# Tail of the expert phase: the last expert's down projection, combine and output stores split into four column blocks, with a new down-weight layout

A Trainium2 kernel in Tile, reviewed for correctness before it was run.

## The reference

~~~python
import jax, jax.numpy as jnp
from jax import lax
import numpy as np
D_MODEL = 2048
BATCH = 1
SEQ = 256
DEPTH = 1
MIX_WIDTH = D_MODEL
HGRN_WIDTH = MIX_WIDTH // 2
HGRN_DK = 128
HGRN_HEADS = HGRN_WIDTH // HGRN_DK
HGRN_DV = HGRN_WIDTH // HGRN_HEADS
HGRN_CHUNK = 64
MLA_WIDTH = MIX_WIDTH - HGRN_WIDTH
MLA_V_DIM = 128
MLA_HEADS = MLA_WIDTH // MLA_V_DIM
MLA_NOPE = 128
MLA_ROPE = 64
MLA_QK = MLA_NOPE + MLA_ROPE
Q_LORA = D_MODEL // 4
KV_LORA = D_MODEL // 8
ATTN_BLOCK = 128
ROPE_BASE = 10000.0
IN_COLS = 4 * HGRN_WIDTH + Q_LORA + KV_LORA + MLA_ROPE
N_GROUPS = 4
EXPERTS_PER_GROUP = 8
N_EXPERTS = N_GROUPS * EXPERTS_PER_GROUP
TOP_K_IN_GROUP = 2
D_EXPERT = D_MODEL // 4
MOE_BLOCK = 256
EPS = 1e-6
kernel_name = "hymba_hgrn2_mla_hmoe_adaln"
def _rmsnorm(x, g):
    xf = x.astype(jnp.float32)
    y = xf * lax.rsqrt(jnp.mean(xf * xf, axis=-1, keepdims=True) + EPS)
    return (y * g.astype(jnp.float32)).astype(x.dtype)
def _modulate(h, shift, scale):
    return h * (1 + scale[:, None, :]) + shift[:, None, :]
def _rope(x, positions):
    inv_freq = ROPE_BASE ** (-jnp.arange(0, MLA_ROPE, 2, dtype=jnp.float32) / MLA_ROPE)
    ang = positions.astype(jnp.float32)[..., None] * inv_freq
    cos = jnp.cos(ang)[:, :, None, :]
    sin = jnp.sin(ang)[:, :, None, :]
    xf = x.astype(jnp.float32)
    x1, x2 = xf[..., : MLA_ROPE // 2], xf[..., MLA_ROPE // 2:]
    out = jnp.concatenate([x1 * cos - x2 * sin, x2 * cos + x1 * sin], axis=-1)
    return out.astype(x.dtype)
def _hgrn2_chunked(q, f_logit, v, lb):
    B, S = q.shape[0], q.shape[1]
    C = HGRN_CHUNK
    N = S // C
    f = lb + (1.0 - lb) * jax.nn.sigmoid(f_logit.astype(jnp.float32))
    log_f = jnp.log(f)
    k = 1.0 - f
    qf = q.astype(jnp.float32) * HGRN_DK ** -0.5
    vf = v.astype(jnp.float32)
    def chunks(t):
        return t.reshape(B, N, C, t.shape[2], t.shape[3]).transpose(0, 3, 1, 2, 4)
    qc, kc, vc, lfc = chunks(qf), chunks(k), chunks(vf), chunks(log_f)
    b = jnp.cumsum(lfc, axis=3)
    b_last = b[..., C - 1:C, :]
    b_mid = b[..., C // 2 - 1:C // 2, :]
    q_in = qc * jnp.exp(b - b_mid)
    k_in = kc * jnp.exp(b_mid - b)
    A = jnp.einsum('bhnqd,bhnkd->bhnqk', q_in, k_in)
    causal = jnp.tril(jnp.ones((C, C), dtype=bool))
    A = jnp.where(causal, A, 0.0)
    o_intra = jnp.einsum('bhnqk,bhnkv->bhnqv', A, vc)
    U = jnp.einsum('bhnkd,bhnkv->bhndv', kc * jnp.exp(b_last - b), vc)
    decay = jnp.exp(b_last[..., 0, :])
    def step(state, xs):
        d, u = xs
        return d[..., None] * state + u, state
    s0 = jnp.zeros((B, q.shape[2], HGRN_DK, v.shape[3]), jnp.float32)
    _, s_prev = lax.scan(step, s0, (jnp.moveaxis(decay, 2, 0), jnp.moveaxis(U, 2, 0)))
    s_prev = jnp.moveaxis(s_prev, 0, 2)
    o_inter = jnp.einsum('bhnqd,bhndv->bhnqv', qc * jnp.exp(b), s_prev)
    o = o_intra + o_inter
    return o.transpose(0, 2, 3, 1, 4).reshape(B, S, q.shape[2], v.shape[3])
def _causal_block_attention(q, k, v):
    B, H, S, dqk = q.shape
    dv = v.shape[-1]
    nb = S // ATTN_BLOCK
    scale = dqk ** -0.5
    qb = q.reshape(B, H, nb, ATTN_BLOCK, dqk).transpose(2, 0, 1, 3, 4)
    k_pos = jnp.arange(S)
    neg = jnp.finfo(jnp.float32).min
    def one_block(args):
        qblk, blk = args
        s = jnp.einsum('bhqd,bhkd->bhqk', qblk, k).astype(jnp.float32) * scale
        q_pos = blk * ATTN_BLOCK + jnp.arange(ATTN_BLOCK)
        s = jnp.where(k_pos[None, :] <= q_pos[:, None], s, neg)
        p = jax.nn.softmax(s, axis=-1)
        return jnp.einsum('bhqk,bhkv->bhqv', p.astype(v.dtype), v)
    out = lax.map(one_block, (qb, jnp.arange(nb)))
    return out.transpose(1, 0, 3, 2, 4).reshape(B, S, H, dv)
def _hier_moe(h, w_group, b_group, w_router, b_router, w_gate, w_up, w_down):
    B, S, D = h.shape
    T = B * S
    xt = h.reshape(T, D)
    g_logits = (xt @ w_group).astype(jnp.float32) + b_group.astype(jnp.float32)
    g_prob = jax.nn.softmax(g_logits, axis=-1)
    g_sel = jnp.argmax(g_logits, axis=-1)
    p_group = jnp.take_along_axis(g_prob, g_sel[:, None], axis=-1)[:, 0]
    e_logits = ((xt @ w_router).astype(jnp.float32) + b_router.astype(jnp.float32))
    e_logits = e_logits.reshape(T, N_GROUPS, EXPERTS_PER_GROUP)
    e_in = jnp.take_along_axis(e_logits, g_sel[:, None, None], axis=1)[:, 0]
    top_val, top_idx = lax.top_k(e_in, TOP_K_IN_GROUP)
    weights = p_group[:, None] * jax.nn.softmax(top_val, axis=-1)
    expert_ids = g_sel[:, None] * EXPERTS_PER_GROUP + top_idx
    A = T * TOP_K_IN_GROUP
    e_flat = expert_ids.reshape(A).astype(jnp.int32)
    w_flat = weights.reshape(A)
    tok = jnp.arange(A, dtype=jnp.int32) // TOP_K_IN_GROUP
    counts = jax.ops.segment_sum(jnp.ones((A,), jnp.int32), e_flat, num_segments=N_EXPERTS)
    padded = ((counts + MOE_BLOCK - 1) // MOE_BLOCK) * MOE_BLOCK
    pad_end = jnp.cumsum(padded)
    pad_start = pad_end - padded
    start = jnp.cumsum(counts) - counts
    order = jnp.argsort(e_flat)
    e_sorted = e_flat[order]
    dest_sorted = pad_start[e_sorted] + (jnp.arange(A, dtype=jnp.int32) - start[e_sorted])
    dest = jnp.zeros((A,), jnp.int32).at[order].set(dest_sorted.astype(jnp.int32))
    n_blocks = -(-A // MOE_BLOCK) + N_EXPERTS
    R = n_blocks * MOE_BLOCK
    x_buf = jnp.zeros((R, D), xt.dtype).at[dest].set(xt[tok])
    blk_start = jnp.arange(n_blocks, dtype=jnp.int32) * MOE_BLOCK
    blk_e = jnp.minimum(jnp.searchsorted(pad_end, blk_start, side='right'), N_EXPERTS - 1)
    def expert_block(args):
        xb, e = args
        hid = jax.nn.silu(xb @ w_gate[e]) * (xb @ w_up[e])
        return hid @ w_down[e]
    y_buf = lax.map(expert_block, (x_buf.reshape(n_blocks, MOE_BLOCK, D), blk_e)).reshape(R, D)
    contrib = y_buf[dest] * w_flat[:, None].astype(y_buf.dtype)
    y = jax.ops.segment_sum(contrib, tok, num_segments=T)
    return y.reshape(B, S, D)
def setup_inputs(seed: int = 0) -> dict:
    key = jax.random.key(seed)
    ks = jax.random.split(key, 24)
    L = DEPTH
    def w(k, shape, fan_in, mult=1.0):
        return jax.random.normal(k, shape, jnp.float32) * (mult * fan_in ** -0.5)
    def gain(k, shape):
        return 1.0 + 0.02 * jax.random.normal(k, shape, jnp.float32)
    x = jax.random.normal(ks[0], (BATCH, SEQ, D_MODEL), jnp.float32)
    c = jax.random.normal(ks[1], (BATCH, D_MODEL), jnp.float32)
    offsets = jax.random.randint(ks[2], (BATCH, 1), 0, 512, dtype=jnp.int32)
    positions = offsets + jnp.arange(SEQ, dtype=jnp.int32)[None, :]
    return {
        "x": x,
        "c": c,
        "positions": positions,
        "w_ada": w(ks[3], (L, D_MODEL, 6 * D_MODEL), D_MODEL, 0.5),
        "b_ada": 0.01 * jax.random.normal(ks[4], (L, 6 * D_MODEL), jnp.float32),
        "norm1_g": gain(ks[5], (L, D_MODEL)),
        "w_in": w(ks[6], (L, D_MODEL, IN_COLS), D_MODEL),
        "hgrn_lb_logits": 1.0 + 0.1 * jax.random.normal(ks[7], (L + 1, HGRN_WIDTH), jnp.float32),
        "hgrn_onorm_g": gain(ks[8], (L, HGRN_DV)),
        "q_a_norm_g": gain(ks[9], (L, Q_LORA)),
        "w_q_up": w(ks[10], (L, Q_LORA, MLA_HEADS * MLA_QK), Q_LORA),
        "kv_a_norm_g": gain(ks[11], (L, KV_LORA)),
        "w_kv_up": w(ks[12], (L, KV_LORA, MLA_HEADS * (MLA_NOPE + MLA_V_DIM)), KV_LORA),
        "q_norm_g": gain(ks[13], (L, MLA_QK)),
        "k_norm_g": gain(ks[14], (L, MLA_QK)),
        "attn_onorm_g": gain(ks[15], (L, MLA_V_DIM)),
        "w_out": w(ks[16], (L, MIX_WIDTH, D_MODEL), MIX_WIDTH),
        "norm2_g": gain(ks[17], (L, D_MODEL)),
        "w_group": w(ks[18], (L, D_MODEL, N_GROUPS), D_MODEL),
        "b_group": 0.01 * jax.random.normal(ks[19], (L, N_GROUPS), jnp.float32),
        "w_router": w(ks[20], (L, D_MODEL, N_EXPERTS), D_MODEL),
        "b_router": 0.01 * jax.random.normal(ks[21], (L, N_EXPERTS), jnp.float32),
        "w_gate": w(ks[22], (L, N_EXPERTS, D_MODEL, D_EXPERT), D_MODEL),
        "w_up": w(jax.random.fold_in(ks[22], 1), (L, N_EXPERTS, D_MODEL, D_EXPERT), D_MODEL),
        "w_down": w(ks[23], (L, N_EXPERTS, D_EXPERT, D_MODEL), D_EXPERT),
    }
def reference(x, c, positions, w_ada, b_ada, norm1_g, w_in, hgrn_lb_logits, hgrn_onorm_g,
              q_a_norm_g, w_q_up, kv_a_norm_g, w_kv_up, q_norm_g, k_norm_g, attn_onorm_g,
              w_out, norm2_g, w_group, b_group, w_router, b_router, w_gate, w_up, w_down):
    B, S, D = x.shape
    lb_all = jnp.cumsum(jax.nn.softmax(hgrn_lb_logits.astype(jnp.float32), axis=0), axis=0)
    c_act = jax.nn.silu(c)
    split_idx = [HGRN_WIDTH, 2 * HGRN_WIDTH, 3 * HGRN_WIDTH, 4 * HGRN_WIDTH,
                 4 * HGRN_WIDTH + Q_LORA, 4 * HGRN_WIDTH + Q_LORA + KV_LORA]
    for l in range(DEPTH):
        mod = c_act @ w_ada[l] + b_ada[l]
        sh1, sc1, g1, sh2, sc2, g2 = jnp.split(mod, 6, axis=-1)
        h = _modulate(_rmsnorm(x, norm1_g[l]), sh1, sc1)
        proj = h @ w_in[l]
        hq, hf, hi, hg, q_a, kv_a, k_pe = jnp.split(proj, split_idx, axis=-1)
        def heads_a(t):
            return t.reshape(B, S, HGRN_HEADS, HGRN_DK)
        lb = lb_all[l].reshape(HGRN_HEADS, HGRN_DK)
        o_a = _hgrn2_chunked(heads_a(hq), heads_a(hf), heads_a(hi), lb).astype(x.dtype)
        o_a = _rmsnorm(o_a, hgrn_onorm_g[l]) * jax.nn.silu(heads_a(hg))
        o_a = o_a.reshape(B, S, HGRN_WIDTH)
        qh = (_rmsnorm(q_a, q_a_norm_g[l]) @ w_q_up[l]).reshape(B, S, MLA_HEADS, MLA_QK)
        kv = (_rmsnorm(kv_a, kv_a_norm_g[l]) @ w_kv_up[l]).reshape(B, S, MLA_HEADS, MLA_NOPE + MLA_V_DIM)
        k_nope, v = kv[..., :MLA_NOPE], kv[..., MLA_NOPE:]
        kh = jnp.concatenate(
            [k_nope, jnp.broadcast_to(k_pe[:, :, None, :], (B, S, MLA_HEADS, MLA_ROPE))], axis=-1)
        qh = _rmsnorm(qh, q_norm_g[l])
        kh = _rmsnorm(kh, k_norm_g[l])
        qh = jnp.concatenate([qh[..., :MLA_NOPE], _rope(qh[..., MLA_NOPE:], positions)], axis=-1)
        kh = jnp.concatenate([kh[..., :MLA_NOPE], _rope(kh[..., MLA_NOPE:], positions)], axis=-1)
        o_b = _causal_block_attention(qh.transpose(0, 2, 1, 3), kh.transpose(0, 2, 1, 3),
                                      v.transpose(0, 2, 1, 3))
        o_b = _rmsnorm(o_b, attn_onorm_g[l]).reshape(B, S, MLA_WIDTH)
        mix = jnp.concatenate([o_a, o_b], axis=-1) @ w_out[l]
        x = x + g1[:, None, :] * mix
        h2 = _modulate(_rmsnorm(x, norm2_g[l]), sh2, sc2)
        y = _hier_moe(h2, w_group[l], b_group[l], w_router[l], b_router[l],
                      w_gate[l], w_up[l], w_down[l])
        x = x + g2[:, None, :] * y
    return x
_drawn_inputs = setup_inputs
def setup_inputs(seed=0):
    import zlib
    import numpy as np
    out = dict(_drawn_inputs(seed))
    spreads = {}
    factors = {'b_ada': 3.888,
     'norm1_g': 7.026,
     'hgrn_lb_logits': 3.502,
     'hgrn_onorm_g': 8.0,
     'q_a_norm_g': 8.0,
     'kv_a_norm_g': 8.0,
     'q_norm_g': 8.0,
     'k_norm_g': 8.0,
     'attn_onorm_g': 7.709,
     'norm2_g': 6.153,
     'b_group': 8.0,
     'b_router': 54.562}
    for name, (base, spread) in spreads.items():
        noise = np.random.default_rng([zlib.crc32(name.encode()), seed]).standard_normal(out[name].shape)
        drawn = base * np.exp(spread * noise) if base else spread * noise
        out[name] = __import__('jax').numpy.asarray(drawn.astype(out[name].dtype))
    for name, factor in factors.items():
        out[name] = (out[name] * factor).astype(out[name].dtype)
    return out
~~~

## The kernel before

This version passed the check below.

Parts that the change does not touch are left out, as marked.

~~~python
from contextlib import ExitStack
import numpy as np
import concourse.bass as bass
import concourse.tile as tile
from concourse import mybir
from concourse._compat import with_exitstack
F32 = mybir.dt.float32
F32R = mybir.dt.float32r
I32 = mybir.dt.int32
AF = mybir.ActivationFunctionType
OP = mybir.AluOpType
AX = mybir.AxisListType
PSUM = bass.MemoryType.PSUM
P = 128
D = 2048
RING, NARENA, NTEMP, NSPLIT, RING2 = 4, 14, (8, 6), 4, 2
SPREAD = (1, 4, 7, 5, 5, 2, 0, 0, 0, 2, 1, 1, 0)
EARLY = {33: 1}
HEAD = 2
AHEAD = 3
T = 256
NE = 32
SL = 32
EPS = 1e-6
MAGIC = 12582912.0
NEG = -3.0e38
C_ID, C_TRI64, C_ONE, C_TRI, C_MASK, C_IOTA, C_IOTM, C_FREQ, C_RESET = (
    0, 128, 256, 384, 512, 768, 800, 832, 864)
C_W = 1120
P_C, P_N1, P_N2, P_QA, P_KVA, P_QN, P_KN, P_HO, P_AO, P_LB, P_BA = (
    0, 16, 32, 48, 52, 54, 55, 56, 57, 58, 74)
P_W = 138
R_QPE, R_KPE, R_B = 0, 64, 128
R_W = 164
@with_exitstack
def tile_hybrid_layer(ctx, tc, A, out):
    nc = tc.nc
    V, S, G, PE = nc.vector, nc.scalar, nc.gpsimd, nc.tensor
    cpool = ctx.enter_context(tc.tile_pool(name="consts", bufs=1))
    small = ctx.enter_context(tc.tile_pool(name="small", bufs=5))
    ringA = ctx.enter_context(tc.tile_pool(name="ringA", bufs=RING))
    arena = ctx.enter_context(tc.tile_pool(name="arena", bufs=NARENA))
    psum = ctx.enter_context(tc.tile_pool(name="psum", bufs=1, space=PSUM))
    late = ExitStack()
    ctx.enter_context(late)
    dram = ctx.enter_context(tc.tile_pool(name="dram", bufs=1, space=bass.MemoryType.DRAM))
    tmp_stack = ExitStack()
    split_stack = ExitStack()
    splits = split_stack.enter_context(tc.tile_pool(name="splits", bufs=NSPLIT, side="right"))
    temps = tmp_stack.enter_context(tc.tile_pool(name="temps", bufs=1))
    uid = [0]
    def nm(s):
        uid[0] += 1
        return f"{s}_{uid[0]}"
    def big(shape, name, dt=F32):
        return arena.tile(shape, dt, tag="s", name=nm(name))
    def tmp(shape, name, dt=F32):
        large = int(np.prod(shape[1:])) > 512
        return temps.tile(shape, dt, tag="s" if large else "h", bufs=NTEMP[not large], name=nm(name))
    def sm(n, name="sm"):
        return small.tile([P, n], F32, tag=f"sm{n}", bufs=5 if n < 32 else 3 if n == 64 else 1, name=nm(name))
    def pm(name="pm"):
        return psum.tile([P, 512], F32, tag="m", bufs=3, name=nm(name))
    def pw(name="pw"):
        return psum.tile([P, 512], F32, tag="w", bufs=4, name=nm(name))
    def bc(ap, shape):
        return ap.to_broadcast(shape)
    cst = cpool.tile([P, C_W], F32, name="cst")
    pc = cpool.tile([P, P_W], F32, name="pc")
    pr = cpool.tile([P, R_W], F32, name="pr")
    pos_i = cpool.tile([P, 2], I32, name="pos_i")
    nc.sync.dma_start(pc, A["pcol"])
    nc.sync.dma_start(pos_i, A["pos"])
    ident = cst[:, C_ID:C_ID + 128]
    ones = cst[:, C_ONE:C_ONE + 128]
    tri64 = cst[:, C_TRI64:C_TRI64 + 128]
    reset = cst[:, C_RESET:C_RESET + 256]
    tri = cst[:, C_TRI:C_TRI + 128]
    mask2 = cst[:, C_MASK:C_MASK + 256]
    iota = cst[:, C_IOTA:C_IOTA + 32]
    iotm = cst[:, C_IOTM:C_IOTM + 32]
    pairs = [(2, 3), (4, 5), (6, 7), (8, 9), (0, 1)]
    ad1 = [("ad1", h, c) for h in range(2) for c in range(2)]
    adt = [("adt", kt) for kt in range(4, 16)]
    mods = [("ada", b, ch) for b in ("g1", "sh2", "sc2", "g2") for ch in range(8)]
    last = [[("win", 3, (0, 1))], [("qup", 0), ("kvup", 0), ("win", 3, (2, 3))], [("win", 3, (4, 5))],
            [("qup", 1), ("kvup", 1), ("win", 3, (6, 7))], [("win", 3, (8, 9))]]
    last += [[("wout", 0, j)] for j in range(4)]
    items = ad1[:2]
    def merge(ws, bs):
        done = 0
        for i, w in enumerate(ws):
            items.append(w)
            want = min(len(bs), -(-(i + 1) * len(bs) // len(ws)))
            items.extend(bs[done:want])
            done = want
    merge([("wh", 0, p) for p in pairs], ad1[2:])
    merge([("wh", 1, p) for p in pairs], adt[:4])
    for q in range(1, 3):
        merge([("win", q, p) for p in pairs], adt[4 * q:4 * q + 4])
    late_mods = iter(mods)
    items = [x for i, it in enumerate(items) for x in [it] + [next(late_mods) for _ in range(EARLY.get(i, 0))]]
    for ws, n in zip(last + [[("wout", 1, j)] for j in range(4)], SPREAD):
        items += ws + [next(late_mods) for _ in range(n)]
    g2 = list(late_mods)
    experts = [(k, e, q) for e in range(NE) for k, q in (("gu", 0), ("gu", 1), ("gu", 2), ("gu", 3), ("dn", 0), ("dn", 1))]
    items += experts[:HEAD] + g2 + experts[HEAD:]
    index = {it: i for i, it in enumerate(items)}
    def source(it):
        k = it[0]
        if k == "ad1":
            return A["w_ada_1"][it[1], it[2]], 4096
        if k == "adt":
            return A["w_ada_t"][it[1] - 4], 4096
        if k == "wh":
            if it[2] == (0, 1):
                return A["w_in_1h"][it[1]], 1664
            return A["w_in_h"][it[1], it[2][0] // 2 - 1], 2048
        if k == "ada":
            return A["w_ada"][("g1", "sh2", "sc2", "g2").index(it[1]), it[2]], 4096
        if k == "win":
            if it[2] == (0, 1):
                return A["w_in_1"][it[1] - 1], 3328
            return A["w_in"][it[1] - 1, it[2][0] // 2 - 1], 4096
        if k == "qup":
            return A["w_q_up"][it[1]], 3072
        if k == "kvup":
            return A["w_kv_up"][it[1]], 2048
        if k == "wout":
            return A["w_out"][1 - it[1], it[2]], 4096
        if k == "gu":
            return A["w_gu"][it[1], it[2]], 4096
        return A["w_down"][it[1], it[2]], 4096
    ring = {"next": 0, "cap": [[ringA, RING, 0]], "tile": {}, "limit": len(items)}
    def ring_fill():
        while ring["next"] < ring["limit"]:
            slot = next((c for c in ring["cap"] if c[2] < c[1]), None)
            if slot is None:
                return
            slot[2] += 1
            i = ring["next"]
            src, cols = source(items[i])
            t = slot[0].tile([P, 4096], F32, tag="w", name=nm("wch"))
            nc.sync.dma_start(t[:, :cols], src)
            ring["tile"][i] = (t, slot)
            ring["next"] = i + 1
    def ring_get(it):
        i = index[it]
        assert i in ring["tile"], ("ring order", it, items[ring["next"]])
        return ring["tile"][i][0]
    def ring_done(it):
        t, slot = ring["tile"].pop(index[it])
        slot[2] -= 1
        ring_fill()
    def log_exp_tables(inst):
        load = S.preload_act_table_set("natural_log_exp_and_others")
        tc.add_manual_dep(load.ins, inst.ins.name, mybir.DependencyInfo(mybir.DependencyClass.NoSync, mybir.DependencyReason.DATA),
                          reason="tables")
    def rsqrt(ms, n):
        l = sm(n)
        S.activation(l, ms, AF.Ln)
        y = sm(n)
        S.activation(y, l, AF.Exp, scale=-0.5)
# ... lines 164 to 169 left out
    gate = cpool.tile([P, D], F32, name="gate")
# ... lines 171 to 174 left out
    for j in range(4):
        nc.sync.dma_start(xx[j], A["x"][:, :, 512 * j:512 * j + 512])
    ring["limit"] = 1
    ring_fill()
    brows = big([P, 2, 512], "brows")
    nc.scalar.dma_start(brows[0:128:32], A["b_g"].rearrange("b (j c) -> j b c", j=4))
    nc.sync.dma_start(cst, A["cst"])
    ring["limit"] = len(items)
    ring_fill()
    S.dma_start(pr, A["prow"])
    ca = cpool.tile([P, 16], F32, name="ca")
    cin = pc[:, P_C:P_C + 16]
    one_row = cpool.tile([1, P], F32, name="one_row")
    V.memset(one_row, 1.0)
    for h in range(4):
        ps = pm("pc")
        PE.matmul(ps, one_row, crow[h // 2][:, 512 * (h % 2):512 * (h % 2) + 512], start=True, stop=True)
        g = gate[:, 512 * h:512 * h + 512]
        S.activation(g, ps, AF.Sigmoid)
        V.tensor_mul(g, g, ps)
# ... lines 195 to 197 left out
    rows = cpool.tile([P, 512], F32, name="rows")
    sh1 = cpool.tile([P, 16], F32, name="sh1")
    a1 = cpool.tile([P, 16], F32, name="a1")
    sh2 = cpool.tile([P, 16], F32, name="sh2")
    a2 = cpool.tile([P, 16], F32, name="a2")
    def ad1_chunk(h, c):
        w = ring_get(("ad1", h, c))
        if c == 0:
            acc["1"] = psum.tile([P, 512], F32, tag="a", bufs=1, name=nm("pad1"))
            V.memset(acc["1"], 0.0)
        for i in range(8):
            j, kt = i % 4, 8 * c + i
            PE.matmul(acc["1"][32 * j:32 * j + 1, :], ca[:, kt:kt + 1], w[:, 512 * i:512 * i + 512],
                      start=kt < 4, stop=kt >= 12)
        ring_done(("ad1", h, c))
        if c == 0:
            return
        S.activation(rows, acc["1"], AF.Copy)
        ps = pm("pcol1")
        for n in range(4):
            PE.matmul(ps[:, n:n + 1], rows[:, 128 * n:128 * n + 128], ones[:, 0:1], start=True, stop=True)
        mod_shift(sh1[:, 2 * h:2 * h + 2], ps[:, 0:2], P_BA + 2 * h, 2)
        mod_scale(a1[:, 2 * h:2 * h + 2], ps[:, 2:4], P_BA + 16 + 2 * h, P_N1 + 2 * h, 2)
    def adt_chunk(i):
        w = ring_get(("adt", i))
        r = sm(2, "adt")
        for k in range(2):
            wk = w[:, 2048 * k:2048 * k + 2048]
            with tc.high_priority(-120):
                V.scalar_tensor_tensor(wk, wk, 1.0, gate, op0=OP.mult, op1=OP.mult, accum_out=r[:, k:k + 1])
        ring_done(("adt", i))
        mod_shift(sh1[:, i:i + 1], r[:, 0:1], P_BA + i, 1)
        mod_scale(a1[:, i:i + 1], r[:, 1:2], P_BA + 16 + i, P_N1 + i, 1)
# ... lines 231 to 235 left out
    def ada_chunk(b, ch):
        w = ring_get(("ada", b, ch))
        if ch == 0:
            acc[b] = psum.tile([P, 512], F32, tag="a", bufs=1, name=nm("pada"))
            V.memset(acc[b], 0.0)
        for k in range(2):
            kt = 2 * ch + k
            for j in range(4):
                o = D * k + 512 * j
                PE.matmul(acc[b][32 * j:32 * j + 1, :], ca[:, kt:kt + 1], w[:, o:o + 512], start=kt == 0, stop=kt == 15)
        ring_done(("ada", b, ch))
        if ch == 7:
            ada_end(b)
    def ada_end(b):
        if b in ("g1", "g2"):
# ... lines 251 to 255 left out
            d = dram.tile([4, 512], F32, name=nm("grow"))
            nc.scalar.dma_start(d, brow[0:128:32, :])
            nc.scalar.dma_start(gate, d.rearrange("j c -> (j c)")[None].to_broadcast([P, D]))
        else:
            S.activation(rows, acc[b], AF.Copy)
            pt = pm("pcol")
            for i in range(4):
                PE.transpose(pt[:, 128 * i:128 * i + 128], rows[:, 128 * i:128 * i + 128], ident)
            t = sm(16)
            V.tensor_copy(t.rearrange("p (j s) -> p s j", j=4), pt.rearrange("p (s q) -> p s q", s=4)[:, :, 0:128:32])
            if b == "sh2":
                mod_shift(sh2, t, P_BA + 32, 16)
# ... lines 268 to 287 left out
    rope = cpool.tile([P, 2, 2, 32], F32, name="rope")
    cos, sin = rope[:, 0], rope[:, 1]
    def rotary():
# ... lines 291 to 294 left out
        TWO_PI = 2.0 * np.pi
# ... lines 296 to 313 left out
    def make_h(p):
        q, r = divmod(p, 2)
        if r == 0:
            act[q] = (big([P, 4, 256], "hhi", F32R), big([P, 4, 256], "hlo", F32R))
        hi, lo = act[q]
        h32 = tmp([P, 2, 256], "h32")
        ps = pm("pxT")
        for i in range(2):
            for t in range(2):
                c = 256 * i + 128 * t
                d0 = 128 * (2 * r + i)
                PE.transpose(ps[:, c:c + 128], xx[q][:, t, d0:d0 + 128], ident)
        for i in range(2):
            kt = 2 * p + i
            S.activation(h32[:, i], ps[:, 256 * i:256 * i + 256], AF.Identity, scale=a1[:, kt:kt + 1],
                         bias=sh1[:, kt:kt + 1])
        sl = slice(2 * r, 2 * r + 2)
        S.activation(hi[:, sl], h32, AF.Copy)
        V.tensor_sub(lo[:, sl], h32, hi[:, sl])
    lbc = cpool.tile([P, 16], F32, name="lbc")
# ... lines 334 to 346 left out
    def dense(wt, ncol, kts, lhs, end, turned=False):
        ps = [pw("pacc") for _ in range(2)]
        for i, kt in enumerate(kts):
            w = wt[:, i * ncol:i * ncol + ncol]
            s = splits.tile([P, 2, 512], F32R, tag="s", name=nm("split"))
# ... lines 352 to 355 left out
            if turned:
                for h in range(4):
                    c = slice(128 * h, 128 * h + 128)
                    o = ps[h // 2][:, 256 * (h % 2):256 * (h % 2) + 256]
                    PE.matmul(o, s[:, 0, c], hi, start=first and h % 2 == 0, stop=False, skip_group_check=True)
                    PE.matmul(o, s[:, 0, c], lo, start=False, stop=False, skip_group_check=True)
                    PE.matmul(o, s[:, 1, c], hi, start=False, stop=stop, skip_group_check=True)
                continue
            for t in range(2):
                c = slice(128 * t, 128 * t + 128)
                o = ps[t][:, :ncol]
                PE.matmul(o, hi[:, c], s[:, 0, :ncol], start=first, stop=False)
# ... lines 368 to 370 left out
    def w_in(it):
        k, q, ns = it
        wt = ring_get(it)
        kts = range(4 * q, 4 * q + 4) if k == "win" else range(2 * q, 2 * q + 2)
        fresh = kts[0] == 0
# ... lines 376 to 511 left out
    ss2 = cpool.tile([P, 8], F32, name="ss2")
# ... lines 513 to 518 left out
    def router_weights():
# ... lines 520 to 531 left out
        rb = cpool.tile([P, 36], F32, name="rb")
# ... lines 533 to 555 left out
    def mla_pre():
# ... lines 557 to 568 left out
        M["sskpe"] = cpool.tile([P, 2], F32, name="sskpe")
# ... lines 570 to 591 left out
        kr = cpool.tile([P, 2, 64], F32, name="kr")
# ... lines 593 to 600 left out
    M = {}
# ... lines 602 to 614 left out
    def mla(g):
# ... lines 616 to 639 left out
        for t in range(2):
            V.tensor_scalar(ss[:, 24 + 4 * t:28 + 4 * t], ss[:, 8 + 4 * t:12 + 4 * t],
                            M["sskpe"][:, t:t + 1], None, op0=OP.add)
        ring_done(("qup", g))
        ring_done(("kvup", g))
        ms = sm(16)
        V.tensor_add(ms[:, 0:8], ss[:, 0:8], ss[:, 16:24])
# ... lines 647 to 665 left out
        for t in range(2):
            for x, dst, gn in ((qn, qT, P_QN), (kn, kT, P_KN)):
                ps = pm("pqk")
                for h in range(4):
                    PE.transpose(ps[:, 128 * h:128 * h + 128], x[:, t, 128 * h:128 * h + 128], ident)
                S.activation(dst[:, t], ps, AF.Copy, scale=pc[:, gn:gn + 1])
            ps = pm("ppe")
            for i in range(2):
                PE.transpose(ps[:, 128 * i:128 * i + 128], qr[:, t, 2 * i:2 * i + 2], ident)
                PE.transpose(ps[:, 256 + 128 * i:384 + 128 * i], kp[:, t, 128 * i:128 * i + 128], ident)
            for r0 in range(2):
                V.tensor_copy(qz[64 * r0:64 * r0 + 64, t, r0::2, :],
# ... lines 678 to 683 left out
        for t, hs in ((0, (0, 1, 2, 3)), (1, (0, 1)), (1, (2, 3))):
            nk = t + 1
            n = len(hs)
            ps = pm("psc")
            for a, h in enumerate(hs):
                for k in range(nk):
                    c = 128 * (nk * a + k)
                    PE.matmul(ps[:, c:c + 128], qT[:, t, 128 * h:128 * h + 128], kT[:, k, 128 * h:128 * h + 128],
                              start=True, stop=False)
                    PE.matmul(ps[:, c:c + 128], qz[:, t, h], kpT[:, k, 128 * (h // 2):128 * (h // 2) + 128],
                              start=False, stop=True)
            s = tmp([P, n, 128 * nk], "s")
            V.scalar_tensor_tensor(s, ps.rearrange("p (a b) -> p a b", a=n), scale,
# ... lines 697 to 700 left out
            for a, h in enumerate(hs):
                S.activation(s[:, a], s[:, a], AF.Exp, bias=mx[:, a:a + 1],
                             accum_out=den[:, 4 * t + h:4 * t + h + 1])
            ps = pm("ppT")
            sf = s.rearrange("p a b -> p (a b)")
            for i in range(4):
                PE.transpose(ps[:, 128 * i:128 * i + 128], sf[:, 128 * i:128 * i + 128], ident)
            pT = tmp([P, 512], "pT")
            V.tensor_copy(pT, ps)
            if po[t] is None:
                po[t] = pm("pov")
            for a, h in enumerate(hs):
                for k in range(nk):
# ... lines 714 to 722 left out
        V.tensor_mul(o4, o4, bc(r[:, :, None], [P, 8, 128]))
        hi, lo = big([P, 4, 256], "mhi", F32R), big([P, 4, 256], "mlo", F32R)
        mixT[2 + g] = (hi, lo)
        for t in range(2):
            ps = pm("pmt")
            for h in range(4):
                PE.transpose(ps[:, 128 * h:128 * h + 128], o[:, t, 128 * h:128 * h + 128], ident)
            mix_out(ps, pc[:, P_AO:P_AO + 1], hi, lo, t)
    def close_temps():
        nonlocal moe
        tmp_stack.close()
        ringB = late.enter_context(tc.tile_pool(name="ringB", bufs=RING2))
        moe = late.enter_context(tc.tile_pool(name="moe", bufs=2))
        ring["cap"].append([ringB, RING2, 0])
        ring_fill()
    moe = None
    after = {
        ("ad1", 0, 0): norm1,
# ... lines 741 to 749 left out
    for it in items[:index[("gu", 0, 0)]]:
        if it[0] == "ad1":
            ad1_chunk(it[1], it[2])
        elif it[0] == "adt":
            adt_chunk(it[1])
        elif it[0] == "ada":
            ada_chunk(it[1], it[2])
        elif it[0] in ("win", "wh"):
            w_in(it)
        elif it[0] == "wout":
            w_out(it[1], it[2])
        elif it[0] == "kvup":
            mla(it[1])
        if it in after:
            after[it]()
        if it[0] == "adt" and it[1] % 2 == 1:
            make_h(it[1] // 2)
        elif it[0] == "ad1" and it[2] == 1:
            make_h(it[1])
    split_stack.close()
    ringC = late.enter_context(tc.tile_pool(name="ringC", bufs=1, side="right"))
# ... lines 771 to 779 left out
    def first_max(vals, n):
        m = sm(2, "mx")
        V.tensor_reduce(m, vals, AX.X, OP.max)
        q = sm(2 * n, "eq").rearrange("p (t e) -> p t e", t=2)
        V.tensor_tensor(q, vals, bc(m[:, :, None], [P, 2, n]), op=OP.is_equal)
        V.tensor_mul(q, q, bc(iotm[:, None, :n], [P, 2, n]))
        f = sm(2, "ft")
        V.tensor_reduce(f, q, AX.X, OP.min)
        V.tensor_tensor(q, bc(iotm[:, None, :n], [P, 2, n]), bc(f[:, :, None], [P, 2, n]), op=OP.is_equal)
        return q, m
    gl = lg[:, :, 0:4]
    goh, gm = first_max(gl, 4)
    ng = sm(2)
    V.tensor_scalar(ng, gm, -1.0, None, op0=OP.mult)
    pg = sm(2)
    for t in range(2):
        junk = sm(4)
        S.activation(junk, gl[:, t], AF.Exp, bias=ng[:, t:t + 1], accum_out=pg[:, t:t + 1])
    V.reciprocal(pg, pg)
    V.tensor_scalar(goh, goh, -1.0, -NEG, op0=OP.add, op1=OP.mult)
# ... lines 800 to 814 left out
    W = cpool.tile([P, 2, 32], F32, name="W")
    sel = cpool.tile([P, 2, 32], F32, name="sel")
    rank = cpool.tile([P, 2, 32], F32, name="rank")
# ... lines 818 to 820 left out
    V.tensor_add(W, oh1, oh2)
    ps = pm("prank")
    PE.matmul(ps[:, 0:32], tri, sel[:, 0], start=True, stop=True)
    PE.matmul(ps[:, 32:64], ones, sel[:, 0], start=True, stop=False)
    PE.matmul(ps[:, 32:64], tri, sel[:, 1], start=False, stop=True)
    V.scalar_tensor_tensor(rank, ps[:, 0:64].rearrange("p (t e) -> p t e", t=2), 1.0, sel, op0=OP.add, op1=OP.mult)
    V.tensor_scalar(rank, rank, -1.0, None, op0=OP.add)
    rmax = sm(2)
    V.tensor_reduce(rmax[:, 0:1], rank.rearrange("p t e -> p (t e)"), AX.X, OP.max)
    ps = pm("prm")
    PE.transpose(ps[0:1, :128], rmax[:, 0:1], ident)
    V.tensor_reduce(rmax[0:1, 1:2], ps[0:1, :128], AX.X, OP.max)
    V.tensor_scalar(rmax[0:1, 1:2], rmax[0:1, 1:2], 1.0 / SL, 0.5 / SL - 0.5, op0=OP.mult, op1=OP.add)
    V.tensor_scalar(rmax[0:1, 1:2], rmax[0:1, 1:2], MAGIC, MAGIC, op0=OP.add, op1=OP.subtract)
    rounds = cpool.tile([1, 1], I32, name="rounds")
    V.tensor_copy(rounds, rmax[0:1, 1:2])
    XT, PWT = {}, {}
    def gate_rows():
        for j in range(4):
            ps = pw("pg2")
            PE.matmul(ps, ones[32 * j:32 * j + 1, :], brows[32 * j:32 * j + 1, 1], start=True, stop=True, tile_position=(32 * j, 0))
            S.activation(gate[:, 512 * j:512 * j + 512], ps, AF.Copy)
    def dispatch(G4):
        oh = moe.tile([P, 2, 4, SL], F32, tag="oh", bufs=2, name=nm("oh"))
        es = slice(4 * G4, 4 * G4 + 4)
        V.tensor_tensor(oh, bc(rank[:, :, es, None], [P, 2, 4, SL]), bc(iota[:, None, None, :], [P, 2, 4, SL]),
                        op=OP.is_equal)
        ohr = moe.tile([P, 2, 4, SL], F32, tag="ohr", bufs=1, name=nm("ohr"))
        for t in range(2):
            V.tensor_scalar(ohr[:, t], oh[:, t], r2[:, t:t + 1], None, op0=OP.mult)
        V.tensor_mul(oh, oh, bc(W[:, :, es, None], [P, 2, 4, SL]))
        yield
        xt = [big([P, 8, 128], "XT") for _ in range(2)]
        XT[G4] = xt
        for q in range(4):
            ps = pm("pgat")
            for i in range(4):
                kt = 4 * q + i
                for t in range(2):
                    PE.matmul(ps[:, 128 * i:128 * i + 128], x2[kt // 4][:, t, 128 * (kt % 4):128 * (kt % 4) + 128],
                              ohr[:, t], start=t == 0, stop=t == 1)
            for i in range(4):
                kt = 4 * q + i
                dst, src = xt[kt // 8][:, kt % 8], ps[:, 128 * i:128 * i + 128]
                S.activation(dst, src, AF.Identity, bias=sh2[:, kt:kt + 1], scale=a2[:, kt:kt + 1])
            yield
        pt = moe.tile([P, 256], F32, tag="pwt", bufs=2, name=nm("pwt"))
        ps = pm("ppwt")
        for t in range(2):
            PE.transpose(ps[:, 128 * t:128 * t + 128], oh[:, t], ident)
        V.tensor_copy(pt, ps[:, :256])
        PWT[G4] = pt
        yield
    accx = [None] * 4
    def combine(G4, Y4, js=range(4)):
        for j in js:
            if G4 == 0:
                accx[j] = big([P, 2, 512], "accx")
            for t in range(2):
                ps = pw("pcmb")
                PE.matmul(ps, PWT[G4][:, 128 * t:128 * t + 128], Y4[j // 2][:, 512 * (j % 2):512 * (j % 2) + 512],
                          start=True, stop=True)
                V.tensor_add(accx[j][:, t], (x2 if G4 == 0 else accx)[j][:, t], ps)
            if G4 == 7:
                nc.scalar.dma_start(out[:, :, 512 * j:512 * j + 512], accx[j])
    H = {}
    def hidden(gu):
        sg = moe.tile([P, 128], F32, tag="sg", bufs=2, name=nm("sgu"))
        S.activation(sg, gu[:, 0:128], AF.Silu)
        hid = moe.tile([P, 128], F32, tag="hid", bufs=2, name=nm("hid"))
        V.tensor_mul(hid, sg, gu[:, 128:256])
        ps = pm("phT")
        PE.transpose(ps[:, :128], hid, ident)
        H["T"] = moe.tile([P, 128], F32, tag="hT", bufs=2, name=nm("hT"))
        S.activation(H["T"], ps[:, :128], AF.Copy)
    def down(q, w, Y, r):
        py = pw("py")
        for kt in range(4):
            for j in range(4):
                PE.matmul(py[32 * j:32 * j + 32, :256], H["T"][:, 32 * kt:32 * kt + 32],
                          w[:, 1024 * kt + 256 * j:1024 * kt + 256 * j + 256], start=kt == 0, stop=kt == 3)
        for j in range(4):
            c = 1024 * q + 256 * j
            V.tensor_mul(Y[q][r:r + 32, 256 * j:256 * j + 256], py[32 * j:32 * j + 32, :256], gate[32 * j:32 * j + 32, c:c + 256])
    for it in g2:
        ada_chunk(it[1], it[2])
    side = dispatch(0)
    for _ in range(AHEAD):
        next(side)
    Y4 = None
    for e in range(NE):
        G4, e4 = divmod(e, 4)
        if e4 == 0:
            Y4 = [big([P, 1024], "Y4") for _ in range(2)]
        if e4 == 1 and G4 < 7:
            side = dispatch(G4 + 1)
        gu = pm("pgu")
        for q in range(4):
            w = ring_get(("gu", e, q))
            for i in range(4):
                kt = 4 * q + i
                for j in range(4):
                    PE.matmul(gu[32 * j:32 * j + 32, :256], XT[G4][kt // 8][:, kt % 8, 32 * e4:32 * e4 + 32],
                              w[:, 1024 * i + 256 * j:1024 * i + 256 * j + 256], start=kt == 0, stop=kt == 15)
            ring_done(("gu", e, q))
            if q < 3 or e == 0:
                next(side, None)
        if e == 0:
            for _ in side:
                pass
        if e == 0:
            gate_rows()
        hidden(gu)
        for q in range(2):
            down(q, ring_get(("dn", e, q)), Y4, 32 * e4)
            ring_done(("dn", e, q))
            if e4 == 3:
                combine(G4, Y4, (2 * q, 2 * q + 1))
    ecnt = cpool.tile([P, 1], F32, name="ecnt")
    XTo = big([P, 16, SL], "XTo")
    Yo = [big([P, 1024], "Yo") for _ in range(2)]
    n_rounds = nc.values_load(rounds, min_val=0, max_val=T // SL - 1)
    with tc.For_i(0, n_rounds, 1):
        V.tensor_scalar(rank, rank, -float(SL), None, op0=OP.add)
        V.memset(ecnt, 0.0)
        with tc.For_i(0, NE, 1) as ei:
            eq = sm(32)
            V.tensor_scalar(eq, iota, ecnt, None, op0=OP.is_equal)
            V.tensor_scalar(ecnt, ecnt, 1.0, None, op0=OP.add)
            re = sm(4)
            for k, src in ((0, rank), (2, W)):
                pr_ = sm(64, "pr").rearrange("p (t e) -> p t e", t=2)
                V.tensor_mul(pr_, src, bc(eq[:, None, :], [P, 2, 32]))
                V.tensor_reduce(re[:, k:k + 2], pr_, AX.X, OP.add)
            oh = sm(64, "oho").rearrange("p (t e) -> p t e", t=2)
            ohr = sm(64, "ohro").rearrange("p (t e) -> p t e", t=2)
            V.tensor_tensor(oh, bc(re[:, 0:2, None], [P, 2, SL]), bc(iota[:, None, :], [P, 2, SL]), op=OP.is_equal)
            V.tensor_mul(ohr, oh, bc(r2[:, :, None], [P, 2, SL]))
            V.tensor_mul(oh, oh, bc(re[:, 2:4, None], [P, 2, SL]))
            for kt in range(16):
                ps = pm("pgo")
                for t in range(2):
                    PE.matmul(ps[:, :SL], x2[kt // 4][:, t, 128 * (kt % 4):128 * (kt % 4) + 128], ohr[:, t],
                              start=t == 0, stop=t == 1)
                S.activation(XTo[:, kt], ps[:, :SL], AF.Identity, bias=sh2[:, kt:kt + 1], scale=a2[:, kt:kt + 1])
            pt = moe.tile([P, 256], F32, tag="pwt", bufs=2, name=nm("pwto"))
            ps = pm("ppo")
            for t in range(2):
                PE.transpose(ps[:SL, 128 * t:128 * t + 128], oh[:, t], ident)
            V.tensor_copy(pt[:SL], ps[:SL, :256])
            gu = pm("pguo")
            for q in range(4):
                w = ringA.tile([P, 4096], F32, tag="w", name=nm("wo"))
                nc.sync.dma_start(w, A["w_gu"][bass.ds(ei, 1), q].rearrange("e p c -> p (e c)"))
                for i in range(4):
                    kt = 4 * q + i
# ... lines 977 to 980 left out
            for q in range(2):
                w = ringA.tile([P, 4096], F32, tag="w", name=nm("wo"))
                nc.sync.dma_start(w, A["w_down"][bass.ds(ei, 1), q].rearrange("e p c -> p (e c)"))
                down(q, w, Yo, 0)
            for j in range(4):
                for t in range(2):
                    ps = pw("pco")
                    PE.matmul(ps, pt[:SL, 128 * t:128 * t + 128], Yo[j // 2][0:32, 512 * (j % 2):512 * (j % 2) + 512],
                              start=True, stop=True)
                    V.tensor_add(accx[j][:, t], accx[j][:, t], ps)
        for j in range(4):
            nc.scalar.dma_start(out[:, :, 512 * j:512 * j + 512], accx[j])
def _consts():
    c = np.zeros((P, C_W), np.float32)
# ... lines 995 to 1007 left out
def _layout(i):
    ac = np.ascontiguousarray
    col = lambda v: np.asarray(v).reshape(-1, P).T
    row = lambda v: np.broadcast_to(np.asarray(v).reshape(1, -1), (P, np.asarray(v).size))
    L = {}
    L["cst"] = _consts()
    L["x"] = ac(np.asarray(i["x"])[0].reshape(2, P, D).transpose(1, 0, 2))
    L["pos"] = ac(np.asarray(i["positions"])[0].reshape(2, P).T)
    lbl = np.asarray(i["hgrn_lb_logits"])
    qn, kn = np.asarray(i["q_norm_g"])[0], np.asarray(i["k_norm_g"])[0]
    L["pcol"] = ac(np.concatenate(
        [col(i["c"]), col(i["norm1_g"]), col(i["norm2_g"]), col(i["q_a_norm_g"]), col(i["kv_a_norm_g"]),
         col(qn[:128]), col(kn[:128]), col(i["hgrn_onorm_g"]), col(i["attn_onorm_g"]), col(lbl[0]), col(lbl[1])], axis=1))
    L["prow"] = ac(np.concatenate(
        [row(qn[128:]), row(kn[128:]), row(i["b_group"]), row(i["b_router"])], axis=1))
    wr = np.concatenate([np.asarray(i["w_group"])[0], np.asarray(i["w_router"])[0]], axis=1)
    L["w_r"] = ac(wr.reshape(16, P, 36).transpose(1, 0, 2))
    wa = np.asarray(i["w_ada"])[0].reshape(16, P, 6, 2048)
    ba = np.asarray(i["b_ada"])[0].reshape(6, 2048)
    sh1, sc1, g1, sh2, sc2, g2 = range(6)
    L["pcol"] = ac(np.concatenate([L["pcol"]] + [col(ba[k]) for k in (sh1, sc1, sh2, sc2)], axis=1))
    L["crow"] = np.asarray(i["c"]).reshape(1, D)
    L["b_g"] = ac(ba[[g1, g2]])
    wt = lambda b: wa[:, :, b].reshape(D, 16, P).transpose(1, 2, 0)
    L["w_ada_t"] = np.stack([wt(sh1), wt(sc1)], axis=2).reshape(16, P, 4096)[4:]
    t = np.stack([wa[:, :, b, :512].reshape(2, 8, P, 2, 256) for b in (sh1, sc1)], axis=4)
    L["w_ada_1"] = ac(t.transpose(3, 0, 2, 1, 4, 5)).reshape(2, 2, P, 4096)
    L["w_ada"] = np.stack([wa[:, :, b].reshape(8, 2, P, 2048).transpose(0, 2, 1, 3) for b in (g1, sh2, sc2, g2)]
                          ).reshape(4, 8, P, 4096)
    w = np.asarray(i["w_in"])[0].reshape(16, P, 4928).transpose(1, 0, 2)
    cols = [slice(4096, 4608), slice(4608, 4928)]
    for g in range(2):
        for o in (1024, 3072, 2048, 0):
            cols.append(slice(o + 512 * g, o + 512 * g + 512))
    t = np.empty((4, 4, P, 2, 4, 512), np.float32)
    for q in range(4):
        for p in range(4):
            for k in range(2):
                t[q, p, :, k] = w[:, 4 * q:4 * q + 4, cols[2 + 2 * p + k]]
    L["w_in"] = t.reshape(4, 4, P, 4096)[1:]
    L["w_in_h"] = ac(t[0].reshape(4, P, 2, 2, 2, 512).transpose(3, 0, 1, 2, 4, 5)).reshape(2, 4, P, 2048)
    L["w_in_1h"] = np.stack([np.concatenate(
        [w[:, 2 * h:2 * h + 2, cols[k]].reshape(P, -1) for k in range(2)], axis=1) for h in range(2)])
    L["w_in_1"] = np.stack([np.concatenate(
        [w[:, 4 * q:4 * q + 4, cols[k]].reshape(P, -1) for k in range(2)], axis=1) for q in range(1, 4)])
    w = np.asarray(i["w_q_up"])[0].reshape(4, P, 2, 4, 192)
    L["w_q_up"] = np.stack([np.concatenate(
        [w[:, :, g, :, :128].transpose(1, 0, 2, 3).reshape(P, 2048), w[:, :, g, :, 128:].transpose(1, 0, 2, 3).reshape(P, 1024)],
        axis=1) for g in range(2)])
    w = np.asarray(i["w_kv_up"])[0].reshape(2, P, 2, 4, 2, 128)
    L["w_kv_up"] = ac(w.transpose(2, 1, 4, 0, 3, 5)).reshape(2, P, 2048)
    w = np.asarray(i["w_out"])[0].reshape(2, 8, P, 4, 512)
    L["w_out"] = ac(w.transpose(0, 3, 2, 1, 4)).reshape(2, 4, P, 4096)
    t = np.empty((NE, 4, P, 4, 4, 2, 128), np.float32)
    for k, name in enumerate(("w_gate", "w_up")):
        w = np.asarray(i[name])[0].reshape(NE, 4, 4, P, 4, 128)
        t[:, :, :, :, :, k, :] = w.transpose(0, 1, 3, 2, 4, 5)
    L["w_gu"] = t.reshape(NE, 4, P, 4096)
    w = np.asarray(i["w_down"])[0].reshape(NE, 4, P, 2, 1024)
    L["w_down"] = ac(w.transpose(0, 3, 2, 1, 4)).reshape(NE, 2, P, 4096)
    return L
def kernel(**inputs):
    import concourse.bacc as bacc
    from concourse.bass_utils import run_bass_kernel_spmd
    nc = bacc.Bacc("TRN2", target_bir_lowering=False, num_devices=1)
    arrays, aps = {}, {}
    for name, a in _layout(inputs).items():
        arrays[f"in_{name}_dram"] = a
        aps[name] = nc.dram_tensor(f"in_{name}_dram", a.shape, mybir.dt.from_np(a.dtype), kind="ExternalInput").ap()
    out = nc.dram_tensor("out_0_dram", (2, P, D), F32, kind="ExternalOutput").ap()
    with tile.TileContext(nc) as tc:
        tile_hybrid_layer(tc, aps, out.rearrange("t p d -> p t d"))
    r = run_bass_kernel_spmd(nc, [arrays], core_ids=[0])
    return r.results[0]["out_0_dram"].reshape(1, T, D)
~~~

## The change

The change shortens the kernel's tail, where the last expert's down weights, the group's combine and the output stores stand one after another. The last expert's down weights arrive as four half-size chunks, and each chunk yields one finished 512-column block of the output, which is stored at once in two halves on two queues. The other three experts of the last group are combined one expert earlier over 96 rows. The one-hot matrix and the gate layout that the last expert needs are prepared beforehand in the side generator.

~~~diff
--- before.py
+++ after.py
@@ -103,8 +103,9 @@
     for ws, n in zip(last + [[("wout", 1, j)] for j in range(4)], SPREAD):
         items += ws + [next(late_mods) for _ in range(n)]
     g2 = list(late_mods)
     experts = [(k, e, q) for e in range(NE) for k, q in (("gu", 0), ("gu", 1), ("gu", 2), ("gu", 3), ("dn", 0), ("dn", 1))]
+    experts[-2:] = [("dl", NE - 1, r) for r in range(4)]
     items += experts[:HEAD] + g2 + experts[HEAD:]
     index = {it: i for i, it in enumerate(items)}
     def source(it):
         k = it[0]
@@ -129,8 +130,10 @@
         if k == "wout":
             return A["w_out"][1 - it[1], it[2]], 4096
         if k == "gu":
             return A["w_gu"][it[1], it[2]], 4096
+        if k == "dl":
+            return A["w_down"][it[1], it[2] // 2][:, 2048 * (it[2] % 2):2048 * (it[2] % 2) + 2048], 2048
         return A["w_down"][it[1], it[2]], 4096
     ring = {"next": 0, "cap": [[ringA, RING, 0]], "tile": {}, "limit": len(items)}
     def ring_fill():
         while ring["next"] < ring["limit"]:
@@ -870,20 +873,52 @@
             PE.transpose(ps[:, 128 * t:128 * t + 128], oh[:, t], ident)
         V.tensor_copy(pt, ps[:, :256])
         PWT[G4] = pt
         yield
+    L = {}
+    def last_rows(e):
+        oh = moe.tile([P, 2, 4, SL], F32, tag="oh", bufs=2, name=nm("ohl"))
+        V.tensor_tensor(oh, bc(rank[:, :, e:e + 1, None], [P, 2, 4, SL]), bc(iota[:, None, None, :], [P, 2, 4, SL]),
+                        op=OP.is_equal)
+        V.tensor_mul(oh, oh, bc(W[:, :, e:e + 1, None], [P, 2, 4, SL]))
+        yield
+        L["pt"] = moe.tile([P, 256], F32, tag="pwt", bufs=2, name=nm("ptl"))
+        ps = pm("pptl")
+        for t in range(2):
+            PE.transpose(ps[:, 128 * t:128 * t + 128], oh[:, t], ident)
+        V.tensor_copy(L["pt"], ps[:, :256])
+        yield
+        L["g"] = big([P, 4, 128], "gl")
+        for j in range(4):
+            p = slice(32 * j, 32 * j + 32)
+            V.tensor_copy(L["g"][p], gate[p].rearrange("p (r j c) -> p r j c", r=4, j=4)[:, :, j])
+        yield
+    def last_down(r, w):
+        py = pw("pyl")
+        for kt in range(4):
+            for j in range(4):
+                PE.matmul(py[32 * j:32 * j + 32, :128], H["T"][:, 32 * kt:32 * kt + 32],
+                          w[:, 512 * kt + 128 * j:512 * kt + 128 * j + 128], start=kt == 0, stop=kt == 3)
+        y = moe.tile([P, 128], F32, tag="yl", bufs=2, name=nm("yl"))
+        V.tensor_mul(y, py[:, :128], L["g"][:, r])
+        for t in range(2):
+            ps = pw("pcl")
+            for j in range(4):
+                p = slice(32 * j, 32 * j + 32)
+                PE.matmul(ps[:, 128 * j:128 * j + 128], L["pt"][p, 128 * t:128 * t + 128], y[p], start=True, stop=True,
+                          tile_position=(32 * j, 0))
+            V.tensor_add(accx[r][:, t], accx[r][:, t], ps)
+            (nc.sync, nc.scalar)[t].dma_start(out[:, t, 512 * r:512 * r + 512], accx[r][:, t])
     accx = [None] * 4
-    def combine(G4, Y4, js=range(4)):
+    def combine(G4, Y4, js=range(4), n=P):
         for j in js:
             if G4 == 0:
                 accx[j] = big([P, 2, 512], "accx")
             for t in range(2):
                 ps = pw("pcmb")
-                PE.matmul(ps, PWT[G4][:, 128 * t:128 * t + 128], Y4[j // 2][:, 512 * (j % 2):512 * (j % 2) + 512],
+                PE.matmul(ps, PWT[G4][:n, 128 * t:128 * t + 128], Y4[j // 2][:n, 512 * (j % 2):512 * (j % 2) + 512],
                           start=True, stop=True)
                 V.tensor_add(accx[j][:, t], (x2 if G4 == 0 else accx)[j][:, t], ps)
-            if G4 == 7:
-                nc.scalar.dma_start(out[:, :, 512 * j:512 * j + 512], accx[j])
     H = {}
     def hidden(gu):
         sg = moe.tile([P, 128], F32, tag="sg", bufs=2, name=nm("sgu"))
         S.activation(sg, gu[:, 0:128], AF.Silu)
@@ -897,9 +932,10 @@
         py = pw("py")
         for kt in range(4):
             for j in range(4):
                 PE.matmul(py[32 * j:32 * j + 32, :256], H["T"][:, 32 * kt:32 * kt + 32],
-                          w[:, 1024 * kt + 256 * j:1024 * kt + 256 * j + 256], start=kt == 0, stop=kt == 3)
+                          w[:, 2048 * (j // 2) + 512 * kt + 256 * (j % 2):2048 * (j // 2) + 512 * kt + 256 * (j % 2) + 256],
+                          start=kt == 0, stop=kt == 3)
         for j in range(4):
             c = 1024 * q + 256 * j
             V.tensor_mul(Y[q][r:r + 32, 256 * j:256 * j + 256], py[32 * j:32 * j + 32, :256], gate[32 * j:32 * j + 32, c:c + 256])
     for it in g2:
@@ -913,8 +949,10 @@
         if e4 == 0:
             Y4 = [big([P, 1024], "Y4") for _ in range(2)]
         if e4 == 1 and G4 < 7:
             side = dispatch(G4 + 1)
+        elif e == NE - 3:
+            side = last_rows(NE - 1)
         gu = pm("pgu")
         for q in range(4):
             w = ring_get(("gu", e, q))
             for i in range(4):
@@ -930,13 +968,20 @@
                 pass
         if e == 0:
             gate_rows()
         hidden(gu)
+        if e == NE - 1:
+            for r in range(4):
+                last_down(r, ring_get(("dl", e, r)))
+                ring_done(("dl", e, r))
+            break
         for q in range(2):
             down(q, ring_get(("dn", e, q)), Y4, 32 * e4)
             ring_done(("dn", e, q))
             if e4 == 3:
                 combine(G4, Y4, (2 * q, 2 * q + 1))
+            elif e == NE - 2:
+                combine(G4, Y4, (2 * q, 2 * q + 1), 96)
     ecnt = cpool.tile([P, 1], F32, name="ecnt")
     XTo = big([P, 16, SL], "XTo")
     Yo = [big([P, 1024], "Yo") for _ in range(2)]
     n_rounds = nc.values_load(rounds, min_val=0, max_val=T // SL - 1)
@@ -1062,10 +1107,10 @@
     for k, name in enumerate(("w_gate", "w_up")):
         w = np.asarray(i[name])[0].reshape(NE, 4, 4, P, 4, 128)
         t[:, :, :, :, :, k, :] = w.transpose(0, 1, 3, 2, 4, 5)
     L["w_gu"] = t.reshape(NE, 4, P, 4096)
-    w = np.asarray(i["w_down"])[0].reshape(NE, 4, P, 2, 1024)
-    L["w_down"] = ac(w.transpose(0, 3, 2, 1, 4)).reshape(NE, 2, P, 4096)
+    w = np.asarray(i["w_down"])[0].reshape(NE, 4, P, 2, 2, 512)
+    L["w_down"] = ac(w.transpose(0, 3, 2, 4, 1, 5)).reshape(NE, 2, P, 4096)
     return L
 def kernel(**inputs):
     import concourse.bacc as bacc
     from concourse.bass_utils import run_bass_kernel_spmd
~~~

## The check

The check is the build for the chip, then a run in the instruction-level simulator with its race detector on. The run must end, and the outputs must be finite and agree with the reference within bounds. The ways it can end:

A. it passes
B. a data race: two accesses to the same memory (SBUF, PSUM or DRAM) that nothing orders, a PSUM bank conflict among them
C. a semaphore race: a wait that different increments can meet, or an increment or clear that is not ordered with a wait and can change what the wait sees
D. deadlock or hang: instructions wait on each other for ever, whether the build finds the cycle, the simulator stops, or the run times out
E. NaN or inf turns up in an output or on the way
F. wrong values: finite, but they differ from the reference by more than the check allows
G. a read of memory that was never written or still holds another tile's data, or an access out of bounds
H. the build refuses the kernel: no space, an operand or instruction that the hardware rules do not allow, or a check of the builder such as low-precision accumulation
I. the chip stops the program with an error

## The review, before the run

**Weight layout.** `w.transpose(0, 3, 2, 4, 1, 5)` puts element (q, h, kt, c) at column 2048h + 512kt + c. `down` reads `2048 * (j // 2) + 512 * kt + 256 * (j % 2)`, which is output column 1024q + 256j as before. The overflow loop loads all 4096 columns and calls the same `down`, so it stays consistent. A `dl` chunk r takes q = r//2, h = r%2, so it holds columns 512r to 512r+511. The largest column read is 1536 + 384 + 128 = 2048, exactly what was loaded.

**Last expert algebra.** `py` row 32j+s holds slot s, columns 512r + 128j + c. `L["g"]` on partitions 32j.. takes `[:, :, j]` of the (r, j, c) view of `gate`, the same columns. `oh` repeats expert 31's one-hot four times, so `L["pt"]` row 32j+s is slot s for every j. The four K=32 products fill 128 columns each. Unused slots have zero rows in `pt` and finite `y`.

**Combine of the others.** At e=30 `combine(..., 96)` reads `Y4[:96]` and `PWT[7][:96]`. Rows 0–95 were written by experts 28–30, each q half just before its combine. Rows 96–127 are never written and never read. Expert 31 breaks out before `down`, so it is counted once.

**Generator.** `dispatch(7)` yields six times and gets six `next` calls at e=25 and e=26. At e=29, `G4 < 7` is false and the `elif` installs `last_rows`. Its three stages run at q=0, 1, 2 of that expert, well before e=31.

**Slots.**
- Arena: at e=29 there are 4 `x2`, 4 `accx`, 2 `XT`, 2 `Y4` and `gl`, which is 13 of 14. The earlier peak is already 14. `XTo` and `Yo` come after the last reads of `XT[7]`, `Y4[7]` and `gl`.
- `pwt`: `PWT[7]` and `L["pt"]` fill both slots. `PWT[6]` was last read at e=27.
- `yl` adds 2 × 512 B. Ring B plus `moe` becomes about 41 KiB, in place of temps of about 44 KiB.
- Weight ring: `ring_done` refills. Two more, smaller items do not upset `index` or the order.
- PSUM: `pyl` and two `pcl` per block rotate through the four `w` banks.

**Output.** Each store reads `accx[r][:, t]` after its add. An overflow round's add to `accx` must wait for that store's read, and the later store waits for the add. That chain orders the two writes of `out`, although the first may now come from the sync queue.

**PSUM flags.** The four `pcl` groups are single matmuls with start and stop on disjoint columns. A later start clears bits, not data, and `pcol1` already relies on this. The `py` groups sit in separate quadrants, as in `down`.

**Least trusted place.** The `pcl` matmuls use `tile_position=(32 * j, 0)` with one `ps`. Four different row tiles write one bank, all four quadrants, 128 columns each. The Trainium skill's "PSUM — Partial Sum Buffer" says row tiles must not access one bank at the same time, and reports a collision error for writes of four or more fp32 columns. `gate_rows` uses the same positions but a bank per j, so it is no precedent. No line here puts a wait between the four. On the other side, they are one engine's in-order instructions on one tile, disjoint in bytes, and the same page says matmuls start and complete in program order. A detector that orders accesses by engine order and semaphores has nothing to report; one that models overlapping row tiles would. A run on the chip is a separate risk, and a bank per j would remove it.

**Numerics.** Only the order of the last fp32 additions changes.

Chances: A 0.66, B 0.20, C 0.01, D 0.03, E 0.01, F 0.03, G 0.02, H 0.03, I 0.01.

Forecast: A

## The result

The version failed with a data race.

~~~text
PsumBankConflict: PSUM bank conflict (core 0): PE WRITE(pcl_1408_9638) and the earlier PE WRITE(pcl_1408_9638) both use PSUM bank 5, partitions 0-31, and nothing orders them: the earlier instruction is PE instruction #5996 and engine PE is only synchronized with PE instructions through #5995. PSUM collision: two Tensor Engine matmuls from different row tiles (stationary operands at SBUF partitions 0 and 32, tiling mode 32x128) write the same PSUM bank quadrant (partitions 0-127 and 0-127) without ordering. The PE array runs different row tiles of one tiling mode concurrently; on trn2 this is NRT error 1004 (PSUM_COLLISION) at 4 or more fp32 columns per matmul and silently wrong sums at 1-2 columns. Order the two with a semaphore wait, or put them on different banks. (neuron-cc's scheduler fences such pairs, in a pass concourse does not run; Tile serializes the accesses to each PSUM bank.)
Prior Instruction I-9639 :  PE Matmult wait:S[DVE_49]>=1172 out=[dt.float32@pcl_1408_9638_set:[[512, 128], [1, 128]]] in=[dt.float32@yl_1407_9636_set:[[128, 32], [1, 128]], dt.float32@ptl_1366_9293_set:[[256, 32], [1, 128]]] start_tensor_calc=True stop_tensor_calc=True tile_size=(32, 128) tile_position=(0, 0) 
Current Instruction I-9640 :  PE Matmult out=[dt.float32@pcl_1408_9638_set+128:[[512, 128], [1, 128]]] in=[dt.float32@yl_1407_9636_set+4096:[[128, 32], [1, 128]], dt.float32@ptl_1366_9293_set+8192:[[256, 32], [1, 128]]] start_tensor_calc=True stop_tensor_calc=True tile_size=(32, 128) tile_position=(32, 0) 
~~~

## The repair

A later version passed the same check. Against the failing version:

~~~diff
--- before.py
+++ after.py
@@ -881,37 +881,27 @@
                         op=OP.is_equal)
         V.tensor_mul(oh, oh, bc(W[:, :, e:e + 1, None], [P, 2, 4, SL]))
         yield
         L["pt"] = moe.tile([P, 256], F32, tag="pwt", bufs=2, name=nm("ptl"))
         ps = pm("pptl")
         for t in range(2):
             PE.transpose(ps[:, 128 * t:128 * t + 128], oh[:, t], ident)
         V.tensor_copy(L["pt"], ps[:, :256])
         yield
-        L["g"] = big([P, 4, 128], "gl")
-        for j in range(4):
-            p = slice(32 * j, 32 * j + 32)
-            V.tensor_copy(L["g"][p], gate[p].rearrange("p (r j c) -> p r j c", r=4, j=4)[:, :, j])
-        yield
     def last_down(r, w):
         py = pw("pyl")
-        for kt in range(4):
-            for j in range(4):
-                PE.matmul(py[32 * j:32 * j + 32, :128], H["T"][:, 32 * kt:32 * kt + 32],
-                          w[:, 512 * kt + 128 * j:512 * kt + 128 * j + 128], start=kt == 0, stop=kt == 3)
-        y = moe.tile([P, 128], F32, tag="yl", bufs=2, name=nm("yl"))
-        V.tensor_mul(y, py[:, :128], L["g"][:, r])
+        for j in range(4):
+            PE.matmul(py[32 * j:32 * j + 32, :], H["T"][:, 32 * j:32 * j + 32], w[:, 512 * j:512 * j + 512], start=True, stop=True)
+        y = big([P, 512], "yl")
+        V.tensor_mul(y, py, gate[:, 512 * r:512 * r + 512])
         for t in range(2):
             ps = pw("pcl")
-            for j in range(4):
-                p = slice(32 * j, 32 * j + 32)
-                PE.matmul(ps[:, 128 * j:128 * j + 128], L["pt"][p, 128 * t:128 * t + 128], y[p], start=True, stop=True,
-                          tile_position=(32 * j, 0))
+            PE.matmul(ps, L["pt"][:, 128 * t:128 * t + 128], y, start=True, stop=True)
             V.tensor_add(accx[r][:, t], accx[r][:, t], ps)
             (nc.sync, nc.scalar)[t].dma_start(out[:, t, 512 * r:512 * r + 512], accx[r][:, t])
     accx = [None] * 4
     def combine(G4, Y4, js=range(4), n=P):
         for j in js:
             if G4 == 0:
                 accx[j] = big([P, 2, 512], "accx")
             for t in range(2):
                 ps = pw("pcmb")
~~~

## Why

The fault is the inner loop of `last_down`. For each half `t`, one tile `ps = pw("pcl")` takes four matmuls, each with `L["pt"][p, 128 * t:128 * t + 128]` as stationary operand, `y[p]` as moving operand and `tile_position=(32 * j, 0)`.

Here `p` is 32 partitions, so each matmul contracts over K=32 and occupies a different 32-row strip of the array. The stationary slice is 128 columns wide, so each output covers all 128 partitions, that is all four quadrants. The output `ps[:, 128 * j:128 * j + 128]` changes column with `j` but stays in one [P, 512] fp32 tile, which is one 2 KiB bank.

The message names the first two of these. I-9639 has `tile_position=(0, 0)` and writes the bank from column 0, so it is j=0. I-9640 has `tile_position=(32, 0)` and writes at `+128`, so it is j=1. Their `yl_1407` and `pcl_1408` carry consecutive name counters. The `pcl` tile for t=1 would take the next number, so this is t=0.

I-9639 waits on `S[DVE_49]>=1172`. I-9640 prints no wait at all. The detector knows PE to be synchronized with PE instructions only through #5995, and the earlier write is #5996. In its model different row tiles of one tiling mode run concurrently, so issue order does not separate the two writes. Disjoint columns do not help, because the conflict is counted per bank and quadrant.

Two other kinds of partial tile in the printed code differ. `down` and the `pyl` matmuls use K=128 and place output j at partitions 32j to 32j+31. Those are column tiles, each in its own quadrant. `gate_rows` does use row tiles at `(32 * j, 0)`, but calls `pw("pg2")` inside the loop, so each j gets its own bank.

The repair removes the row tiles. The four matmuls into `pcl` become one: `PE.matmul(ps, L["pt"][:, 128 * t:128 * t + 128], y, start=True, stop=True)`, with K=128 and 512 columns. One matmul per bank leaves no second row tile to collide with.

To keep the result the same, the down projection is regrouped. `py[32 * j:32 * j + 32, :]` now holds the partial product of hidden slice j over all 512 columns of block r, from `w[:, 512 * j:512 * j + 512]`. Before, row group j held the full sum for one 128-column piece. `L["pt"]` repeats expert 31's one-hot rows four times, so the K=128 contraction sums over slots and over the four hidden slices at once. The gate multiplies each partial product before that sum, which is equal up to fp32 rounding.

This cures the fault rather than hiding it: the concurrent row-tile writes no longer exist. The other edits follow from the regrouping. `L["g"]` and its yield go because `gate[:, 512 * r:512 * r + 512]` already has the right columns on every partition. `y` grows to [P, 512] and moves to the arena. The weight layout, the ring items, the 96-row combine and the split stores are unchanged and had no part in the failure.

A smaller repair would give each j its own `pw` bank, or put a semaphore wait between the matmuls. No run of either is shown.

The evidence shows only one conflict. The later j, the other t and the other r have the same form but were not reported. The message says that Tile serializes accesses to each PSUM bank, yet this pair carries no wait. Why none was placed is not shown.

## On a chip

Yes, harm is to be expected: the Trainium skill's page "PSUM — Partial Sum Buffer" says that two TensorE writes from different row tiles into one bank and quadrant were measured on trn2 to raise error 1004 at four or more fp32 columns per matmul, and each of these writes 128. The tool message says the same; this kernel was not run on a chip.

## The review in hindsight

The review found the cause and chose another letter. It named the `pcl` matmuls as the least trusted place, counted four row tiles on one bank and all four quadrants at 128 columns each, set `gate_rows` aside as no precedent, and saw that no line puts a wait between the four. It then forecast A, with 0.20 on B.

The step that went wrong is "they are one engine's in-order instructions on one tile, disjoint in bytes, and the same page says matmuls start and complete in program order." That general rule was set against the page's own exception for row tiles, which says that software must order them. Disjoint bytes count for nothing in a rule stated per bank and quadrant.

From there it leaned towards a detector that orders accesses "by engine order and semaphores", though it also named one "that models overlapping row tiles", and it called the chip "a separate risk". Nothing shown supported that split between checker and chip. The code already showed the pattern of the documented collision: distinct `32 * j` row positions, 128 stationary columns, one `ps` per t, and no wait written between the matmuls. Whether Tile would place one could not be read from these lines.

## What to carry to other kernels

When a matmul is split into K=32 row tiles, check that no two tiles of one tiling mode with different row positions write the same PSUM bank and quadrant without a wait or an explicit drain between them. Program order on TensorE does not keep the writes of different row tiles of one tiling mode apart, and disjoint columns of one bank do not separate them.

Column tiles in different quadrants of one bank do not meet the condition of this collision. For row tiles, check whether a bank per tile, a wait, or one K=128 contraction as in the repair removes the overlap.
